# A change to a kernel

A Trainium2 kernel in Tile. Each change is traced through the code before it is run; then its result is given, and at the end why.

## The inputs

From the reference program:

~~~python
D_MODEL = 1024
BATCH = 1
SEQ = 512
DEPTH = 2
CHUNK = 64
EPS = 1e-6
CONV_W = 4
N_BRANCH = 4
BR_WIDTH = D_MODEL // 2
RG_BLOCKS = 8
RG_BLOCK = BR_WIDTH // RG_BLOCKS
RG_C = 8.0
SSD_HEAD_DIM = 64
SSD_HEADS = BR_WIDTH // SSD_HEAD_DIM
SSD_GROUPS = 2
SSD_HPG = SSD_HEADS // SSD_GROUPS
SSD_STATE = 128
SSD_XBC = BR_WIDTH + 2 * SSD_GROUPS * SSD_STATE
ML_HEADS = 4
ML_HEAD_DIM = BR_WIDTH // ML_HEADS
RET_HEADS = 4
RET_QK_DIM = 64
RET_V_DIM = BR_WIDTH // RET_HEADS
ROPE_BASE = 10000.0
IN_WIDTHS = (
    BR_WIDTH, BR_WIDTH,
    SSD_XBC, BR_WIDTH, SSD_HEADS,
    BR_WIDTH, BR_WIDTH, BR_WIDTH, BR_WIDTH, BR_WIDTH,
    ML_HEADS, ML_HEADS,
    RET_HEADS * RET_QK_DIM, RET_HEADS * RET_QK_DIM,
    BR_WIDTH, BR_WIDTH,
    N_BRANCH * D_MODEL,
)
W_IN = sum(IN_WIDTHS)
SPLIT_POINTS = tuple(int(v) for v in np.cumsum(IN_WIDTHS)[:-1])
kernel_name = 'hybrid_rglru_ssd_mlstm_retention_encoder'
_first_inputs = setup_inputs
_narrow_inputs = setup_inputs
~~~

The reference program's inputs, by name, type and shape:

~~~text
x: float32 [1, 512, 1024]
norm_g: float32 [2, 1024]
w_in: float32 [2, 1024, 10768]
a_conv_w: float32 [2, 4, 512]
a_conv_b: float32 [2, 512]
a_gate_a_w: float32 [2, 8, 64, 64]
a_gate_a_b: float32 [2, 512]
a_gate_x_w: float32 [2, 8, 64, 64]
a_gate_x_b: float32 [2, 512]
a_lambda: float32 [2, 512]
b_conv_w: float32 [2, 4, 1024]
b_conv_b: float32 [2, 1024]
b_dt_bias: float32 [2, 8]
b_a_log: float32 [2, 8]
b_d_skip: float32 [2, 8]
b_norm_g: float32 [2, 512]
c_i_bias: float32 [2, 4]
c_f_bias: float32 [2, 4]
c_norm_g: float32 [2, 512]
d_norm_g: float32 [2, 512]
w_branch: float32 [2, 4, 512, 1024]
w_out: float32 [2, 1024, 1024]
final_norm_g: float32 [1024]
~~~

## The kernel

This version passes the check below. Parts that the changes do not touch are left out, as marked.

~~~python
import math
from contextlib import ExitStack
import concourse.bass as bass
import concourse.tile as tile
from concourse import mybir
from concourse._compat import with_exitstack
F32 = mybir.dt.float32
F32R = mybir.dt.float32r
AF = mybir.ActivationFunctionType
ALU = mybir.AluOpType
AX = mybir.AxisListType
L = 2
S = 512
D = 1024
P = 128
NT = S // P
W = 512
EPS = 1e-6
KT = D // P
OFF = {}
_o = 0
for _n, _w in (("ax", 512), ("az", 512), ("xbc", 1024), ("bz", 512), ("dt", 8),
               ("cq", 512), ("ck", 512), ("cv", 512), ("co", 512), ("cz", 512),
               ("ci", 4), ("cf", 4), ("dq", 256), ("dk", 256), ("dv", 512),
               ("dz", 512), ("g", 4096)):
    OFF[_n] = _o
    _o += _w
BLOCKS = (
    [("cv", 1)]
    + [("ax", b) for b in range(2)]
    + [("xbc", b) for b in range(4)]
    + [("bz", None)]
    + [("cq", b) for b in range(2)]
    + [("ck", b) for b in range(2)]
    + [("az", b) for b in range(2)]
)
def plan():
    u = []
    def proj(name, b, w=256):
        for h in range(2):
            u.append(("in", OFF[name] + 256 * b, h))
    def merge(n):
        for b in range(4):
            proj("g", 4 * n + b)
            u.append(("br", n, 256 * b))
    def wide(*names):
        for name in names:
            for q in range(4):
                u.append(("in4", OFF[name], q))
    for name, b in BLOCKS:
        if b is None:
            wide(name)
        else:
            proj(name, b)
    merge(0)
    merge(1)
    wide("dq", "dv", "co", "cz", "dz")
    merge(2)
    merge(3)
    for q in range(4):
        u.append(("out4", 0, q))
    for b in range(2, 4):
        for h in range(2):
            u.append(("out", 256 * b, h))
    return u
PLAN = plan()
NU = len(PLAN)
WARM = 14
C_ID, C_TRI, C_MID, C_NEG, C_DE, C_CD, C_KD, C_N = (
    0, 128, 256, 384, 512, 516, 518, 522)
D_DM, D_DS, D_COS, D_SIN, D_N = 0, 512, 768, 1024, 1280
# ... lines 72 to 74 left out
def body(ctx, tc, x_in, wu, wz, ag, pp, br, fg, cst, cstd, out, xs, rows):
    nc = tc.nc
    mm, V, A, G = nc.tensor.matmul, nc.vector, nc.scalar, nc.gpsimd
    cp = ctx.enter_context(tc.tile_pool(name="cp", bufs=1))
    lp = ctx.enter_context(tc.tile_pool(name="lp", bufs=1))
    wp = ctx.enter_context(tc.tile_pool(name="wp", bufs=1))
    hp = ctx.enter_context(tc.tile_pool(name="hp", bufs=1))
    sp = ctx.enter_context(tc.tile_pool(name="sp", bufs=1))
    pm = ctx.enter_context(tc.tile_pool(name="pm", bufs=4, space=bass.MemoryType.PSUM))
    px = ctx.enter_context(tc.tile_pool(name="px", bufs=8 - 4, space=bass.MemoryType.PSUM))
    NH = 36
    NTR = 10
    NTM = 5
    uid = [0]
    def nm(s):
        uid[0] += 1
        return f"{s}_{uid[0]}"
    def heap(name, shape=(P, 512), dt=F32):
        return hp.tile(list(shape), dt, name=nm(name), tag="h", bufs=NH)
    def tran(name, shape=(P, 512), dt=F32):
        return hp.tile(list(shape), dt, name=nm(name), tag="t", bufs=NTR)
    def tmain(name, shape=(P, 512), dt=F32):
        return hp.tile(list(shape), dt, name=nm(name), tag="tm", bufs=NTM)
    def small(name, shape, bufs=2):
        return sp.tile(list(shape), F32, name=nm(name), tag=name, bufs=bufs)
    def psm(shape=(P, 512)):
        return pm.tile(list(shape), F32, name=nm("pm"), tag="pm")
    def psx(shape=(P, 512)):
        return px.tile(list(shape), F32, name=nm("px"), tag="px")
    def bc(ap, n):
        return ap.unsqueeze(len(ap.shape)).to_broadcast(list(ap.shape) + [n])
    def bc1(ap, n):
        sh = list(ap.shape)
        return ap.unsqueeze(1).to_broadcast([sh[0], n] + sh[1:])
    c = cp.tile([P, C_N], F32, name="cst_sb")
# ... lines 110 to 113 left out
    prm = [cp.tile([P, G_N], F32, name=f"pp{l}") for l in range(L)]
    brd = [cp.tile([P, 32], F32, name=f"br{l}") for l in range(L)]
    xt = {}
    def load(dst, src):
        tc.keep_in_program_order(nc.sync.dma_start(dst, src))
    def load_x(src, t, h, q=None):
        xt[t, h] = heap("x")
        tc.keep_in_program_order((q or nc.sync).dma_start(
            xt[t, h], src[t * P:(t + 1) * P, h * 512:(h + 1) * 512]))
    ones = cp.tile([P, P], F32, name="ones")
    mhalf = cp.tile([P, 4], F32, name="mhalf")
    phalf = cp.tile([P, 1], F32, name="phalf")
    ptiny = cp.tile([P, 1], F32, name="ptiny")
    pscale = cp.tile([P, 1], F32, name="pscale")
    cd = cp.tile([P, D_N], F32, name="cstd_sb")
    sD = cp.tile([P, 2, 2, P], F32, name="sD")
    ng0 = cp.tile([P, KT], F32, name="ng0")
    junk1 = cp.tile([P, 1], F32, name="junk1")
    with tc.high_priority():
        load_x(x_in, 0, 0)
        load_x(x_in, 0, 1, nc.scalar)
# ... lines 135 to 138 left out
        G.memset(mhalf, -0.5)
        warm = psx([P, P])
        for _ in range(WARM):
            mm(warm, ones, ones, start=True, stop=True)
    agw0 = heap("agw")
    def late_loads():
        load(prm[0], pp[0])
        load(c[:, P:], cst[:, P:])
        load(agw0, ag[0])
        load(cd, cstd)
        for l in range(1, L):
            load(prm[l], pp[l])
            load(brd[l], br[l:l + 1, :].to_broadcast([P, 32]))
        G.memset(sD, 0.0)
        G.memset(phalf, 0.5)
        G.memset(ptiny, 1e-17)
        G.memset(pscale, 20.0 * math.log(2.0))
    class Stream:
        def __init__(self):
            self.nxt = 0
            self.ready = {}
            self.raw = []
        def load(self):
            i = self.nxt
            self.nxt += 1
            l, r = divmod(i, NU + 2)
            with tc.high_priority():
                if r < 2:
                    n = 4 * 272
                    src = wz[l, r]
                else:
                    n = 1024
                    src = wu[l * NU + r - 2]
                if i < 2:
                    raw = wp.tile([P, n], F32, name=nm("wr"), tag=("wh", "wl")[i], bufs=4)
                else:
                    raw = wp.tile([P, n], F32, name=nm("wr"), tag="wr", bufs=3)
                load(raw, src)
                if i < 5:
                    self.raw.append(raw)
                    return
                self.split(i, raw)
        def split(self, i, raw):
            with tc.high_priority():
                n = raw.shape[1]
                hi = wp.tile([P, n], F32R, name=nm("wh"), tag="wh", bufs=4)
                lo = wp.tile([P, n], F32R, name=nm("wl"), tag="wl", bufs=4)
                h = A.copy(hi, raw)
                if i < 4:
                    fence["A"] = tc.keep_in_program_order(h)
            self.ready[i] = (hi, lo)
            if i >= 5:
                self.low(i, raw)
        def low(self, i, raw):
            with tc.high_priority():
                hi, lo = self.ready[i]
                d = V.tensor_tensor(lo, raw, hi.bitcast(F32), ALU.subtract)
                if i < 4:
                    fence["V"] = tc.keep_in_program_order(d)
        def get(self, i):
            while self.nxt < min(i + 5, L * (NU + 2)):
                self.load()
            return self.ready.pop(i)
    ws = Stream()
    upos = [0]
    def take(n):
        r = [ws.get(upos[0] + j) for j in range(n)]
        upos[0] += n
        return r
    jobs = []
    credit = [0.0]
    def pump(us):
        credit[0] = min(credit[0] + us, 6.0)
        with tc.issue_after(lastpm[0].ins):
            while jobs and credit[0] > 0:
                try:
                    credit[0] -= next(jobs[0][0]) / jobs[0][1]
                except StopIteration:
                    jobs.pop(0)
    lastpm = [None]
    def drain(job):
        while any(j[0] is job for j in jobs):
            for _ in jobs[0][0]:
                pass
            jobs.pop(0)
    def start(job, rate):
        jobs.append((job, rate))
        return job
    def mm3(ps, lh, ll, rh, rl, first, last):
        mm(ps, lh, rh, start=first, stop=False)
        mm(ps, lh, rl, start=False, stop=False)
        lastpm[0] = mm(ps, ll, rh, start=False, stop=last)
        return lastpm[0]
    def proj_T(acts, consume, nu=2):
        us = take(nu)
        for ct in range(2):
            ps = psm()
            n = 4 * nu
            for j in range(n):
                hi, lo = us[j // 4]
                o = (j % 4) * 256 + ct * P
                last = mm3(ps, hi[:, o:o + P], lo[:, o:o + P], acts[j][0], acts[j][1],
                           j == 0, j == n - 1)
            with tc.high_priority():
                consume(ct, ps)
            pump(0.65 * n)
        return last
    def proj_N(acts, consume, w=256, order=range(NT)):
        us = take(2)
        for t in order:
            ps = psm()
            for j in range(8):
                hi, lo = us[j // 4]
                o = (j % 4) * w
                s = slice(t * P, (t + 1) * P)
                mm3(ps[:, :w], acts[j][0][:, s], acts[j][1][:, s],
                    hi[:, o:o + w], lo[:, o:o + w], j == 0, j == 7)
            with tc.high_priority():
                consume(t, ps)
            pump(2.6)
    def proj_W(acts, consume):
        ps = [psm() for _ in range(NT)]
        for q in range(4):
            hi, lo = take(1)[0]
            for t in range(NT):
                s = slice(t * P, (t + 1) * P)
                for i in range(2):
                    j = 2 * q + i
                    o = slice(512 * i, 512 * i + 512)
                    mm3(ps[t], acts[j][0][:, s], acts[j][1][:, s], hi[:, o], lo[:, o], j == 0, j == 7)
                if q == 3:
                    with tc.high_priority():
                        consume(t, ps[t])
                if t % 2:
                    pump(2.6)
    def split(hi, lo, src, scale):
        A.activation(hi, src, AF.Copy, scale=scale)
        V.scalar_tensor_tensor(lo, src, scale, hi.bitcast(F32), ALU.mult, ALU.subtract)
    def pair(name):
        return heap(name + "h", dt=F32R), heap(name + "l", dt=F32R)
    def rsqrt(dst, src, mul, n):
        V.tensor_scalar(dst, src, mul, EPS, ALU.mult, ALU.add)
        G.tensor_tensor(dst, dst, mhalf[:, :n], ALU.pow)
    def transpose4(src, w=P):
        ps = psx()
        for j in range(4):
            nc.tensor.transpose(ps[:, j * P:(j + 1) * P], src[:, j * P:(j + 1) * P], ident)
        return ps
    def softplus(dst, v, shape):
# ... lines 288 to 290 left out
        V.scalar_tensor_tensor(m, v, -1.0, v, ALU.mult, ALU.max)
        A.activation(e, m, AF.Exp, scale=-1.0)
        V.tensor_scalar(m, e, 2.0, None, ALU.add)
        V.reciprocal(m, m)
# ... lines 295 to 302 left out
    def gate2(dst, z):
        A.activation(dst, z, AF.Tanh, scale=0.5)
        V.scalar_tensor_tensor(dst, dst, 1.0, z, ALU.add, ALU.mult)
    ssq = {}
    def square_sum(l, t, col, ap):
        junk = tran("sq")
        A.activation(junk[:, :ap.shape[1]], ap, AF.Square, accum_out=ssq[l][:, t, col:col + 1])
    def partial_sum(l, t):
        v = small("xp", [P, 1], 4)
        V.tensor_reduce(v, ssq[l][:, t, 0:2], AX.X, ALU.add)
        V.tensor_scalar(v, v, 1.0 / D, EPS, ALU.mult, ALU.add)
        return v
    def rstd_of(l, t, part):
        r = small("xr", [P, 1], 4)
        V.tensor_scalar(r, ssq[l][:, t, 2:3], 1.0 / D, part, ALU.mult, ALU.add)
        G.tensor_tensor(r, r, mhalf[:, :1], ALU.pow)
        return r
    def norm_scale(l, t, part):
        r = rstd_of(l, t, part)
        xn = [tmain("xn") for _ in range(2)]
        V.tensor_scalar(xn[0], xt[t, 0], r, None, ALU.mult)
        A.activation(xn[1], xt[t, 1], AF.Copy, scale=r)
        return xn
    def k4(ap):
        return ap.rearrange("p (k s) -> p k s", k=4)
    def norm_turn(l, t, xn, hn):
        for h in range(2):
            ps = transpose4(xn[h])
            o = (slice(None), slice(4 * h, 4 * h + 4), slice(t * P, (t + 1) * P))
            g = prm[l][:, G_NORM + 4 * h:G_NORM + 4 * h + 4]
            V.tensor_tensor(k4(xn[h]), k4(ps), bc(g, P), ALU.mult)
            A.copy(hn[0][o], k4(xn[h]))
            V.tensor_tensor(hn[1][o], k4(xn[h]), hn[0].bitcast(F32)[o], ALU.subtract)
    def head(hn):
        sq_ = ssq[0]
        r = {}
        xn = {}
        def squares(t):
            for h in range(2):
                junk = tran("sq")
                pin(A.activation(junk, xt[t, h], AF.Square, accum_out=sq_[:, t, 2 * h:2 * h + 1]))
        def factor(t):
            v = small("xp", [P, 1], 4)
            pin(V.tensor_scalar(v, sq_[:, t, 0:1], 1.0 / D, EPS, ALU.mult, ALU.add))
            r[t] = small("xr", [P, 1], 4)
            pin(V.tensor_scalar(r[t], sq_[:, t, 2:3], 1.0 / D, v, ALU.mult, ALU.add))
            pin(G.tensor_tensor(r[t], r[t], mhalf[:, :1], ALU.pow))
        def gains(t, h, ps):
            xn[t, h] = heap("xn") if t < 2 else tmain("xn")
            pin(V.tensor_tensor(k4(xn[t, h]), k4(ps), bc(ng0[:, 4 * h:4 * h + 4], P), ALU.mult))
        def turn0():
            dg = small("dg", [P, P], 1)
            pin(V.tensor_scalar(dg, ident, r[0], None, ALU.mult))
            pss = []
            for h in range(2):
                pss.append(psx())
                for j in range(4):
                    s = slice(j * P, (j + 1) * P)
                    pin(mm(pss[h][:, s], xt[0, h][:, s], dg, start=True, stop=True))
            return pss
        def scaled(t):
            xs_ = []
            for h in range(2):
                xs_.append(tran("xs"))
                if t == 2:
                    pin(V.tensor_scalar(xs_[h], xt[t, h], r[t], None, ALU.mult))
                else:
                    pin(A.activation(xs_[h], xt[t, h], AF.Copy, scale=r[t]))
            return xs_
        def turn(t, xs_):
            pss = []
            for h in range(2):
                pss.append(psx())
                for j in range(4):
                    s = slice(j * P, (j + 1) * P)
                    pin(nc.tensor.transpose(pss[h][:, s], xs_[h][:, s], ident))
            return pss
        def part(t, h, which):
            o = (slice(None), slice(4 * h, 4 * h + 4), slice(t * P, (t + 1) * P))
            if which == 0:
                fence["A"] = pin(A.copy(hn[0][o], k4(xn[t, h])))
            else:
                fence["V"] = pin(V.tensor_tensor(hn[1][o], k4(xn[t, h]), hn[0].bitcast(F32)[o], ALU.subtract))
        first = begin(0)
        use = first[2](0)
        bank = {}
        def plain(t, h):
            if h == 0:
                bank[t] = psm()
            for j in range(4):
                pin(mm(bank[t][:, :272], xn[t, h][:, j * P:(j + 1) * P], ws.raw[h][:, 272 * j:272 * j + 272],
                       start=h == 0 and j == 0, stop=h == 1 and j == 3))
        def three(t):
            ps = psm()[:, :272]
            s = slice(t * P, (t + 1) * P)
            for j in range(8):
                hi, lo = ws.ready[j // 4]
                o = slice((j % 4) * 272, (j % 4) * 272 + 272)
                xh, xl = hn[0][:, j, s], hn[1][:, j, s]
                pin(mm(ps, xh, hi[:, o], start=j == 0, stop=False))
                pin(mm(ps, xh, lo[:, o], start=False, stop=False))
                fence["PE"] = pin(mm(ps, xl, hi[:, o], start=False, stop=j == 7))
            return ps
# ... lines 406 to 414 left out
        for _ in range(3):
            ws.load()
        late_loads()
        def parts(t):
            for h in range(2):
                part(t, h, 0)
            for h in range(2):
                part(t, h, 1)
        squares(0)
        factor(0)
        p0 = turn0()
# ... lines 426 to 432 left out
        p1 = turn(1, scaled(1))
# ... lines 434 to 464 left out
        for _ in range(2):
# ... lines 466 to 468 left out
    def new_hn():
        return [hp.tile([P, KT, S], F32R, name=nm("hn"), tag=f"hn{j}", bufs=1) for j in range(2)]
    def load_gates(l):
        t = agw0 if l == 0 else tran("agw")
        if l > 0:
            nc.scalar.dma_start(t, ag[l])
        r = [hp.tile([P, 512], F32R, name=nm("ag"), tag="ag", bufs=2) for _ in range(2)]
        A.copy(r[0], t)
        V.tensor_tensor(r[1], t, r[0].bitcast(F32), ALU.subtract)
        return r
    def conv(ps, p, cw, cb):
        acc = heap("cv")
        A.activation(acc, ps, AF.Identity, scale=p[:, cw + 3:cw + 4], bias=p[:, cb:cb + 1])
        for k in range(1, 4):
            V.scalar_tensor_tensor(acc[:, k:], ps[:, :S - k], p[:, cw + 3 - k:cw + 4 - k],
                                   acc[:, k:], ALU.mult, ALU.add)
        return acc
# ... lines 486 to 488 left out
        for ct in range(4):
# ... lines 490 to 495 left out
        for ct in range(4):
# ... lines 497 to 510 left out
        for ct in range(4):
# ... lines 512 to 522 left out
        for ct in range(4):
            A.activation(qs[ct], qs[ct], AF.Exp, scale=-0.5, bias=pscale)
        yield 1.0
        for ct in range(4):
# ... lines 527 to 542 left out
    def small_gates(l, sm, na):
        a = lp.tile([P, NT, 12], F32, name=nm("a"), tag="a", bufs=1)
        dt_ = lp.tile([P, NT, 12], F32, name=nm("dt"), tag="dt", bufs=1)
# ... lines 546 to 549 left out
        ps = psx([P, 3, NT, 12])
# ... lines 551 to 553 left out
        ea = lp.tile([P, 2, NT, 8], F32, name=nm("ea"), tag="ea", bufs=1)
        A.activation(ea, ps[:, 0:2, :, 0:8], AF.Exp)
        fcs = lp.tile([P, 2, NT, 4], F32, name=nm("fcs"), tag="fcs", bufs=1)
        V.tensor_copy(fcs, ps[:, 0:2, :, 8:12])
        am = lp.tile([P, NT, 12], F32, name=nm("am"), tag="am", bufs=1)
# ... lines 559 to 570 left out
        for t in range(NT):
            s = slice(t * P, (t + 1) * P)
            mm(psB[:, s], a[:, t, 0:8], mid, start=True, stop=True)
            mm(psC[:, s], a[:, t, 8:12], mid, start=True, stop=True)
        rB, rC = tran("rB", [8, 512]), tran("rC", [4, 512])
        A.copy(rB, psB)
        nc.sync.dma_start(rows[l, 0:8], rB)
        V.tensor_tensor(rC, psC, mT, ALU.subtract)
        nc.sync.dma_start(rows[l, 8:12], rC)
        mk = small("mk", [4, NT, 4])
        mTv = mT.rearrange("h (t s) -> h t s", s=P)
        V.tensor_tensor(mk, mTv[:, :, P - 1:P].to_broadcast([4, NT, 4]),
                        bc1(c[0:4, C_KD:C_KD + 4], NT), ALU.mult)
        ps = psx([P, 2, NT, 4])
        mm(ps[:, 0], ones[0:4, :], mk, start=True, stop=True)
        for t in range(NT):
            nc.tensor.transpose(ps[:, 1, t, :], mT[:, t * P:(t + 1) * P], ident[0:4, 0:4])
# ... lines 588 to 592 left out
        em = lp.tile([P, NT, 4], F32, name=nm("em"), tag="em", bufs=1)
        A.activation(em, mtok, AF.Exp, scale=-1.0)
        V.tensor_tensor(fcs[:, 0], fcs[:, 0], mend[:, 0:NT, :], ALU.add)
        V.tensor_tensor(fcs[:, 0], fcs[:, 0], mtok, ALU.subtract)
        V.tensor_tensor(fcs[:, 1], fcs[:, 1], mend[:, 0:NT, :], ALU.add)
        V.tensor_tensor(fcs[:, 1], fcs[:, 1], mend[:, 1:, :], ALU.subtract)
        V.tensor_scalar(fcs, fcs, 0.0, None, ALU.min)
        A.activation(fcs, fcs, AF.Exp)
        return a, dt_, ea, fcs, am, em
    def parameters(l):
        p, b = prm[l], brd[l]
        agt = load_gates(l)
        half = lp.tile([P, 52], F32, name=nm("half"), tag="half", bufs=1)
# ... lines 606 to 609 left out
        ksp = lp.tile([P, 4], F32, name=nm("ksp"), tag="ksp", bufs=1)
# ... lines 611 to 613 left out
        km2 = lp.tile([P, 4], F32, name=nm("km2"), tag="km2", bufs=1)
        V.tensor_scalar(km2, ksp, -8.0, None, ALU.mult)
        V.tensor_scalar(ksp, ksp, 4.0, None, ALU.mult)
        na = lp.tile([P, 8], F32, name=nm("na"), tag="na", bufs=1)
# ... lines 618 to 621 left out
    def behind(e):
        return tc.issue_after(fence[e].ins)
    def begin(l):
        b = brd[l]
        sm = lp.tile([P, NT, 16], F32, name=nm("sm"), tag="sm", bufs=1)
        v1 = []
        for t in range(NT):
            v1.append(heap("v1", [P, 4, 129]))
            tc.keep_in_program_order(G.memset(v1[t][:, :, 128:129], 1.0))
        def use_v(blk):
            def f(t, ps):
                if blk == 0:
                    d = V.tensor_tensor(sm[:, t, :], ps[:, 256:272], b[:, 0:16], ALU.add)
                h = A.copy(v1[t][:, 2 * blk:2 * blk + 2, 0:128],
                           ps[:, 0:256].rearrange("p (h d) -> p h d", d=P))
                if l == 0 and blk == 0:
                    pin(d), pin(h)
                elif blk == 0:
                    fence["V"], fence["A"] = d, h
            return f
        return sm, v1, use_v
    def layer(l, hn, first=None):
        p, b = prm[l], brd[l]
        if l == 0:
            sm, v1, use_v = first
            with behind("A"), behind("V"), behind("PE"):
                ws.split(4, ws.raw[4])
                ws.low(4, ws.raw[4])
                proj_N(hn, use_v(1), order=(2, 3, 0, 1))
        else:
            sm, v1, use_v = begin(l)
            proj_N(hn, use_v(0), 272)
            proj_N(hn, use_v(1))
        with behind('A'), behind('V'):
            half, agt, ksp, km2, na = parameters(l)
        xcs = [None] * 4
        for blk in range(2):
            def use_ax(ct, ps, blk=blk):
                k = 2 * blk + ct
                xcs[k] = conv(ps, p, G_ACW + 4 * k, G_ACB + k)
            last = proj_T(hn, use_ax)
            if blk == 0:
                with tc.issue_after(last.ins):
                    a, dt_, ea, fcs, am, em = small_gates(l, sm, na)
        jA = start(branch_a(l, xcs, agt, ksp, km2), 0.3)
        hA = xcs
        xbc = [None] * 8
        for blk in range(4):
            def use_xbc(ct, ps, blk=blk):
                k = 2 * blk + ct
                acc = conv(ps, half, 4 * k, 32 + k)
                t = tmain("th")
                A.activation(t, acc, AF.Tanh)
                V.scalar_tensor_tensor(acc, t, 1.0, acc, ALU.add, ALU.mult)
                xbc[k] = acc
            proj_T(hn, use_xbc)
        def finish(y, t, yT, gcol):
            ps = transpose4(y)
            s = slice(t * P, (t + 1) * P)
            for j in range(4):
                A.activation(yT[j][:, s], ps[:, j * P:(j + 1) * P], AF.Copy,
                             scale=half[:, gcol + j:gcol + j + 1])
        zB = [heap("zB") for _ in range(NT)]
        proj_W(hn, lambda t, ps: gate2(zB[t], ps))
        yB = [None] * 4
        jB = start(branch_b(l, b, xbc, zB, am, dt_, ea, yB, finish), 1.1)
        qT, kT = [None] * 4, [None] * 4
        for blk in range(2):
            def use_q(ct, ps, blk=blk):
                k = 2 * blk + ct
                qT[k] = heap("qT")
                A.copy(qT[k], ps)
            proj_T(hn, use_q)
        for blk in range(2):
            def use_k(ct, ps, blk=blk):
                k = 2 * blk + ct
                kT[k] = heap("kT")
                A.activation(kT[k], ps, AF.Copy, scale=float(P) ** -0.5)
            proj_T(hn, use_k)
        drain(jA)
        yA = [None] * 4
        for blk in range(2):
            def use_az(ct, ps, blk=blk):
                k = 2 * blk + ct
                z = heap("yA")
                gate2(z, ps)
                V.scalar_tensor_tensor(z, z, 0.5, hA[k], ALU.mult, ALU.mult)
                yA[k] = z
            proj_T(hn, use_az)
        md = [None] * KT
        mp = [None] * KT
        def merge(n, y):
            yT = []
            for k in range(4):
                h, q = pair("y")
                A.copy(h, y[k])
                V.tensor_tensor(q, y[k], h.bitcast(F32), ALU.subtract)
                yT.append((h, q))
            for blk in range(4):
                th = [None, None]
                def use_g(ct, ps):
                    th[ct] = tmain("tg")
                    A.activation(th[ct], ps, AF.Tanh, scale=0.5)
                def use_up(ct, ps, blk=blk):
                    k = 2 * blk + ct
                    if n == 0:
                        md[k] = heap("md")
                        V.scalar_tensor_tensor(md[k], th[ct], 1.0, ps, ALU.add, ALU.mult)
                        return
                    V.scalar_tensor_tensor(th[ct], th[ct], 1.0, ps, ALU.add, ALU.mult)
                    V.tensor_tensor(md[k], md[k], th[ct], ALU.add)
                    if n == 3:
                        mp[k] = pair("mp")
                        A.activation(mp[k][0], md[k], AF.Copy, scale=0.5)
                        V.scalar_tensor_tensor(mp[k][1], md[k], 0.5, mp[k][0].bitcast(F32),
                                               ALU.mult, ALU.subtract)
                proj_T(hn, use_g)
                proj_T(yT, use_up, 1)
        merge(0, yA)
        drain(jB)
        hC = []
        jC = start(branch_c(l, qT, kT, v1, am, fcs, em, hC), 0.4)
        merge(1, yB)
        qk = [None] * NT
        cos = cd[:, D_COS:D_COS + 256].rearrange("p (j t i) -> p j t i", j=2, t=NT)
        sin = cd[:, D_SIN:D_SIN + 256].rearrange("p (j t i) -> p j t i", j=2, t=NT)
        def use_qk(t, ps):
            r = heap("qk", [P, 8, 2, 32])
            u, v = tmain("ropeu", [P, 8, 2, 32]), tmain("ropev", [P, 8, 2, 32])
            for w, f in ((u, cos), (v, sin)):
                V.tensor_tensor(w.rearrange("p (j h) e i -> p j (h e) i", j=2),
                                ps.rearrange("p (j h i) -> p j h i", j=2, i=32),
                                f[:, :, t, :].unsqueeze(2).to_broadcast([P, 2, 8, 32]), ALU.mult)
            V.tensor_tensor(r[:, :, 0, :], u[:, :, 0, :], v[:, :, 1, :], ALU.subtract)
            V.tensor_tensor(r[:, :, 1, :], v[:, :, 0, :], u[:, :, 1, :], ALU.add)
            qk[t] = r
        proj_W(hn, use_qk)
        vD = [heap("vD") for _ in range(NT)]
        proj_W(hn, lambda t, ps: A.copy(vD[t], ps))
        drain(jC)
        yDr = []
        jD = start(branch_d(qk, vD, yDr), 0.35)
        tC = [heap("tC") for _ in range(NT)]
        def use_o(t, ps):
            A.activation(tC[t], ps, AF.Tanh, scale=0.5)
            V.scalar_tensor_tensor(hC[t], tC[t], 1.0, hC[t], ALU.add, ALU.mult)
        proj_W(hn, use_o)
        proj_W(hn, lambda t, ps: gate2(tC[t], ps))
        def finish_cd(y, z, yT, mul, gcol):
            for j in range(4):
                yT[j] = heap("yC")
            for q in range(2):
                for t in (2 * q, 2 * q + 1):
                    head_norm(y[t], z[t], mul)
                    yield 1.2
                if q:
                    for t in range(2):
                        finish(y[t], t, yT, gcol)
                    yield 2.4
            yield 1.2
            for t in range(2, NT):
                finish(y[t], t, yT, gcol)
            yield 2.4
        drain(jD)
        yC = [None] * 4
        jF = start(finish_cd(hC, tC, yC, 0.25 / P, 44), 1.0)
        tD = [heap("tD") for _ in range(NT)]
        proj_W(hn, lambda t, ps: gate2(tD[t], ps))
        drain(jF)
        yD = [None] * 4
# ... lines 792 to 794 left out
        merge(3, yD)
        src = x_in if l == 0 else xs
        for t in range(NT):
            for h in range(2):
                load_x(src, t, h)
        return mp
    def head_norm(y, z, mul):
        sq = tran("sq")
        A.activation(sq, y, AF.Square)
        ss = small("hs", [P, 4])
        V.tensor_reduce(ss, sq.rearrange("p (h d) -> p h d", d=P), AX.X, ALU.add)
        r = small("hr", [P, 4])
        rsqrt(r, ss, mul, 4)
        y3 = y.rearrange("p (h d) -> p h d", d=P)
        V.tensor_tensor(y3, y3, bc(r, P), ALU.mult)
        V.tensor_tensor(y, y, z, ALU.mult)
    def spread(l, h):
        r = tran("row", [P, NT, P])
        nc.sync.dma_start(r.rearrange("p t l -> p (t l)"), rows[l, h:h + 1, :].to_broadcast([P, 512]))
        return r
    def branch_b(l, b, xbc, zB, am, dt_, ea, yB, finish):
        BT, CT = xbc[4:6], xbc[6:8]
        xd, xdt, Bt = [], [], []
        for t in range(NT):
            s = slice(t * P, (t + 1) * P)
            ps = psx()
            for j in range(4):
                nc.tensor.transpose(ps[:, j * P:(j + 1) * P], xbc[j][:, s], ident)
            v = ps.rearrange("p (h d) -> p h d", d=64)
            xdt.append(heap("xdt"))
            V.tensor_tensor(xdt[t].rearrange("p (h d) -> p h d", d=64), v, bc(dt_[:, t, 0:8], 64), ALU.mult)
            xd.append(heap("xd"))
            V.tensor_tensor(xd[t].rearrange("p (h d) -> p h d", d=64), v, bc(b[:, 24:32], 64), ALU.mult)
            if t % 2:
                yield 2.6
        for q in range(2):
            ps = psx()
            for j in range(4):
                t, g = 2 * q + j // 2, j % 2
                nc.tensor.transpose(ps[:, j * P:(j + 1) * P], BT[g][:, t * P:(t + 1) * P], ident)
            Bt.append(heap("Bt"))
            A.copy(Bt[q], ps)
        for g in range(2):
            ps = psx()
            for t in range(NT):
                s = slice(t * P, (t + 1) * P)
# ... lines 841 to 843 left out
            M = []
            dend = small("dend", [P, NT, 4])
            row = spread(l, 4 * g)
            for e in range(4):
                h = 4 * g + e
                E = heap("E", [P, NT, P])
# ... lines 850 to 911 left out
    def branch_c(l, qT, kT, v1, am, fcs, em, hC):
        Ps, Ks = [], []
        row = spread(l, 8)
        for h in range(4):
            E = tran("EC", [P, NT, P])
# ... lines 917 to 979 left out
    def branch_d(qk, vD, ys):
# ... lines 981 to 983 left out
        for t in range(NT):
            s = slice(t * P, (t + 1) * P)
            ps = psx()
            for j in range(4):
                src = qk[t].rearrange("p h e i -> p (h e i)")
                nc.tensor.transpose(ps[:, j * P:(j + 1) * P], src[:, j * P:(j + 1) * P], ident)
            for j in range(2):
                A.copy(qT[j][:, s], ps[:, j * P:(j + 1) * P])
                A.copy(kT[j][:, s], ps[:, (2 + j) * P:(3 + j) * P])
            if t < NT - 1:
                kv = qk[t][:, 4:8].rearrange("p h e i -> p h (e i)")
                V.tensor_tensor(kv, kv, bc(c[:, C_DE:C_DE + 4], 64), ALU.mult)
            kd.append(qk[t][:, 4:8])
            yield 1.0
        qs = []
        for j in range(2):
            q = heap("dqs")
            V.tensor_tensor(q.rearrange("p (t l) -> p t l", l=P), qT[j].rearrange("p (t l) -> p t l", l=P),
                            bc1(cd[:, D_DS + j * P:D_DS + (j + 1) * P], NT), ALU.mult)
            qs.append(q)
        In = []
        for g in range(2):
            ps = [psx([P, NT, P]) for _ in range(2)]
            for t in range(NT):
                s = slice(t * P, (t + 1) * P)
                for i in range(2):
                    r = slice(64 * i, 64 * i + 64)
                    mm(ps[i][:, t], kT[g][r, s], qT[g][r, s], start=True, stop=True)
            for i in range(2):
                h = 2 * g + i
                i_ = heap("In", [P, NT, P])
                V.tensor_tensor(i_, ps[i], bc1(cd[:, D_DM + h * P:D_DM + (h + 1) * P], NT), ALU.mult)
                In.append(i_)
            yield 1.4
        for t in range(NT):
            s = slice(t * P, (t + 1) * P)
            ps = psx([P, 4, P])
            for h in range(4):
                mm(ps[:, h], In[h][:, t], vD[t][:, h * P:(h + 1) * P], start=h == 0, stop=t == 0 and h == 3)
            if t > 0:
                for g in range(2):
                    mm(ps[:, 2 * g:2 * g + 2], qs[g][:, s], sD[:, g].rearrange("p i d -> p (i d)"),
                       start=False, stop=g == 1)
            if t < NT - 1:
                pst = psx([P, 2, P])
                kv = kd[t].rearrange("p h e i -> p h (e i)")
                for h in range(4):
                    r = slice(64 * (h % 2), 64 * (h % 2) + 64)
                    mm(pst[r, h // 2], kv[:, h], vD[t][:, h * P:(h + 1) * P], start=True, stop=True)
                for i in range(2):
                    r = slice(64 * i, 64 * i + 64)
                    if t == 0:
                        V.tensor_copy(sD[r, :, i], pst[r])
                    else:
                        for g in range(2):
                            V.scalar_tensor_tensor(sD[r, g, i], sD[r, g, i], c[r, C_CD + g:C_CD + g + 1],
                                                   pst[r, g], ALU.mult, ALU.add)
            y = heap("yD")
            A.copy(y, ps.rearrange("p h d -> p (h d)"))
            ys.append(y)
            yield 1.2
    ssq[0] = cp.tile([P, NT, 3], F32, name="ssq0")
    hn2 = new_hn()
    hn = [(hn2[0][:, k], hn2[1][:, k]) for k in range(KT)]
    with tc.high_priority():
        first = head(hn2)
    for l in range(L):
        mp = layer(l, hn, first)
        ssq[l + 1] = cp.tile([P, NT, 3], F32, name=f"ssq{l + 1}")
        if l + 1 < L:
            hn2 = new_hn()
            hn = [(hn2[0][:, k], hn2[1][:, k]) for k in range(KT)]
        else:
            fgt = []
            for h in range(2):
                fgt.append(hp.tile([P, 512], F32, name=nm("fgt"), tag="ag", bufs=2))
                nc.scalar.dma_start(fgt[h], fg[:, h * 512:(h + 1) * 512].to_broadcast([P, 512]))
        xo, xo1, parts, turn = {}, {}, {}, []
        def use_out0(t, ps):
            V.tensor_tensor(xt[t, 0], xt[t, 0], ps, ALU.add)
            square_sum(l + 1, t, 0, xt[t, 0])
            if l + 1 == L:
                xo[t] = heap("xo")
                V.tensor_tensor(xo[t], xt[t, 0], fgt[0], ALU.mult)
        proj_W(mp, use_out0)
        for blk in range(1, 3):
            def use_out(t, ps, blk=blk):
# ... lines 1071 to 1075 left out
                if l + 1 == L:
                    if blk == 1:
                        xo1[t] = heap("xo")
                    o = slice(256 * (blk - 1), 256 * blk)
                    V.tensor_tensor(xo1[t][:, o], x_, fgt[1][:, o], ALU.mult)
                if blk == 1:
                    parts[t] = partial_sum(l + 1, t)
                    return
                if l + 1 < L:
                    for h in range(2):
                        nc.scalar.dma_start(xs[t * P:(t + 1) * P, h * 512:(h + 1) * 512], xt[t, h])
                    turn.append((l + 1, t, norm_scale(l + 1, t, parts[t]), hn2))
                else:
                    r = rstd_of(l + 1, t, parts[t])
                    A.activation(xo[t], xo[t], AF.Copy, scale=r)
                    V.tensor_scalar(xo1[t], xo1[t], r, None, ALU.mult)
                    rows_ = slice(t * P, (t + 1) * P)
                    nc.scalar.dma_start(out[rows_, 0:512], xo[t])
                    nc.sync.dma_start(out[rows_, 512:1024], xo1[t])
            proj_N(mp, use_out)
        if turn:
            norm_turn(*turn.pop())
def _constants(np):
# ... lines 1099 to 1107 left out
    for h in range(4):
        d[:, D_DM + h * P:D_DM + (h + 1) * P] = np.where(t >= s, np.exp(lg[h] * np.maximum(t - s, 0)), 0.0)
        c[:, C_DE + h] = np.exp(lg[h] * (P - 1 - i))
        r = slice(64 * (h % 2), 64 * (h % 2) + 64)
        o = D_DS + (h // 2) * P
        d[r, o:o + P] = np.exp(lg[h] * (t + 1))
# ... lines 1114 to 1118 left out
    for j, m in ((0, 1.0), (1, 0.125)):
        for o, f in ((D_COS, np.cos), (D_SIN, np.sin)):
            d[:, o + 128 * j:o + 128 * j + 128] = (m * f(ang)).reshape(NT, P, 32).transpose(1, 0, 2).reshape(P, 128)
    return c.astype(np.float32), d.astype(np.float32)
def kernel(**inputs):
    import numpy as np
    import concourse.bacc as bacc
    from concourse.bass_utils import run_bass_kernel_spmd
    I = {k: np.asarray(v) for k, v in inputs.items()}
    w_in, w_br, w_out = I["w_in"], I["w_branch"], I["w_out"]
    def tile_k(m):
        return m.reshape(-1, P, m.shape[1]).transpose(1, 0, 2).reshape(P, -1)
    wu = np.empty((L * NU, P, 1024), np.float32)
    wz = np.empty((L, 2, P, 4 * 272), np.float32)
    for l in range(L):
        for i, u in enumerate(PLAN):
            if u[0] == "in":
                m = w_in[l, 512 * u[2]:512 * u[2] + 512, u[1]:u[1] + 256]
            elif u[0] == "in4":
                m = w_in[l, 256 * u[2]:256 * u[2] + 256, u[1]:u[1] + 512]
            elif u[0] == "out4":
                m = w_out[l, 256 * u[2]:256 * u[2] + 256, u[1]:u[1] + 512]
            elif u[0] == "br":
                m = w_br[l, u[1], :, u[2]:u[2] + 256]
            else:
                m = w_out[l, 512 * u[2]:512 * u[2] + 512, u[1]:u[1] + 256]
            wu[l * NU + i] = tile_k(m)
        for h in range(2):
            rows = w_in[l, 512 * h:512 * h + 512]
            m = np.concatenate([rows[:, OFF["cv"]:OFF["cv"] + 256], rows[:, OFF["dt"]:OFF["dt"] + 8],
                                rows[:, OFF["cf"]:OFF["cf"] + 4], rows[:, OFF["ci"]:OFF["ci"] + 4]], axis=1)
            wz[l, h] = tile_k(m)
    ag = np.zeros((L, P, 4, P), np.float32)
    ga, gx = I["a_gate_a_w"], I["a_gate_x_w"]
    for ct in range(4):
# ... lines 1154 to 1156 left out
        ag[:, 64:P, ct, 64:P] = ga[:, 2 * ct + 1]
    ag = ag.reshape(L, P, 512)
    def cols(v):
        return v.reshape(L, -1, P).transpose(0, 2, 1)
    def swapped(v):
        return np.roll(cols(v), 64, axis=1)
    def taps(v):
        return v.reshape(L, 4, -1, P).transpose(0, 3, 2, 1).reshape(L, P, -1)
    pp = np.concatenate([cols(I["norm_g"]), taps(I["a_conv_w"]), cols(I["a_conv_b"]), cols(I["a_gate_a_b"]),
                         swapped(I["a_gate_x_b"]), cols(I["a_lambda"]), taps(I["b_conv_w"]), cols(I["b_conv_b"]),
                         cols(I["b_norm_g"]), cols(I["c_norm_g"]), cols(I["d_norm_g"])], axis=2)
    br = np.concatenate([I["b_dt_bias"], I["c_f_bias"], I["c_i_bias"], I["b_a_log"], I["b_d_skip"]], axis=1)
    arrays = {
        "x": I["x"].reshape(S, D), "wu": wu, "wz": wz, "ag": ag, "pp": pp, "br": br,
        "fg": I["final_norm_g"].reshape(1, D),
    }
    arrays["cst"], arrays["cstd"] = _constants(np)
    arrays = {k: np.ascontiguousarray(v) for k, v in arrays.items()}
    nc = bacc.Bacc("TRN2", target_bir_lowering=False, num_devices=1)
    args = [nc.dram_tensor(f"in_{k}_dram", v.shape, mybir.dt.from_np(v.dtype), kind="ExternalInput").ap()
            for k, v in arrays.items()]
    o = nc.dram_tensor("out_0_dram", (S, D), F32, kind="ExternalOutput").ap()
    with tile.TileContext(nc) as tc:
        with tc.tile_pool(name="dram", bufs=1, space=bass.MemoryType.DRAM) as dp:
            xs = dp.tile([S, D], F32, name="xs")
            rows = dp.tile([L, 12, S], F32, name="rows")
            body(tc, *args, o, xs, rows)
    r = run_bass_kernel_spmd(nc, [{f"in_{k}_dram": v for k, v in arrays.items()}], core_ids=[0])
    return r.results[0]["out_0_dram"].reshape(1, S, D)
~~~

## The check

Each version is built for the chip and then run in the instruction-level simulator with its race detector on. The run must end, and the outputs must be finite and agree with the reference within bounds. A version can fail by a data race, a semaphore race, a deadlock, NaN or inf, wrong values, a read of memory that it has not written, or a refusal by the build. The simulator fills memory that was never written with NaN and refuses most reads of bytes that still belong to an earlier tile. Tile gives a tile its slot at its first write; tiles of one tag take their slots in the order in which the code first writes them, while other ready work may be reordered; a deadlock over slots is found when the kernel is built.

## Change 1, to the kernel above

~~~diff
--- before.py
+++ after.py
@@ -34,6 +34,7 @@
     + [("ck", b) for b in range(2)]
     + [("az", b) for b in range(2)]
 )
+SEVEN = (2, 3)
 def plan():
     u = []
     def proj(name, b, w=256):
@@ -41,7 +42,11 @@
             u.append(("in", OFF[name] + 256 * b, h))
     def merge(n):
         for b in range(4):
-            proj("g", 4 * n + b)
+            if n in SEVEN:
+                for h in range(2):
+                    u.append(("in7", OFF["g"] + 256 * (4 * n + b), h))
+            else:
+                proj("g", 4 * n + b)
             u.append(("br", n, 256 * b))
     def wide(*names):
         for name in names:
@@ -177,7 +182,36 @@
                 if i < 5:
                     self.raw.append(raw)
                     return
+                if r >= 2 and PLAN[r - 2][0] == "in7":
+                    self.raw.append(raw)
+                    if PLAN[r - 2][2]:
+                        self.split7(i, *self.raw[-2:])
+                    return
                 self.split(i, raw)
+        def split7(self, i, r0, r1):
+            wt = [[wp.tile([P, 2, 4, P], F32R, name=nm(k), tag=k, bufs=4) for k in ("wh", "wl")] for _ in range(3)]
+            wt.insert(0, [wp.tile([P, 1, 4, P], F32R, name=nm(k), tag=k, bufs=1) for k in ("wah", "wal")])
+            a, b = (r.rearrange("p (i k c) -> p i k c", i=2, k=4) for r in (r0, r1))
+            wa, wb, ws_, wt_ = wt
+            def high(w, s):
+                A.copy(w[0], s)
+            def low(w, s):
+                V.tensor_tensor(w[1], s, w[0].bitcast(F32), ALU.subtract)
+            high(wa, a[:, 0:1])
+            high(wb, b)
+            low(wa, a[:, 0:1])
+            low(wb, b)
+            V.tensor_tensor(b[:, 1], a[:, 1], b[:, 1], ALU.add)
+            V.tensor_tensor(a[:, 1], a[:, 0], a[:, 1], ALU.subtract)
+            V.tensor_tensor(a[:, 0], b[:, 1], a[:, 0], ALU.subtract)
+            V.tensor_tensor(b[:, 0], b[:, 0], a[:, 0], ALU.subtract)
+            high(ws_, a)
+            high(wt_, b)
+            low(ws_, a)
+            low(wt_, b)
+            part = lambda w, j: (w[0][:, j], w[1][:, j])
+            self.ready[i - 1] = dict(A11=part(wa, 0), A12=part(wb, 0), A22=part(wb, 1))
+            self.ready[i] = dict(S1=part(wt_, 1), S2=part(ws_, 0), S3=part(ws_, 1), S4=part(wt_, 0))
         def split(self, i, raw):
             with tc.high_priority():
                 n = raw.shape[1]
@@ -224,10 +258,10 @@
     def start(job, rate):
         jobs.append((job, rate))
         return job
-    def mm3(ps, lh, ll, rh, rl, first, last):
-        mm(ps, lh, rh, start=first, stop=False)
-        mm(ps, lh, rl, start=False, stop=False)
-        lastpm[0] = mm(ps, ll, rh, start=False, stop=last)
+    def mm3(ps, lh, ll, rh, rl, first, last, **kw):
+        mm(ps, lh, rh, start=first, stop=False, **kw)
+        mm(ps, lh, rl, start=False, stop=False, **kw)
+        lastpm[0] = mm(ps, ll, rh, start=False, stop=last, **kw)
         return lastpm[0]
     def proj_T(acts, consume, nu=2):
         us = take(nu)
@@ -640,7 +674,7 @@
                     fence["V"], fence["A"] = d, h
             return f
         return sm, v1, use_v
-    def layer(l, hn, first=None):
+    def layer(l, hn, hn2, first=None):
         p, b = prm[l], brd[l]
         if l == 0:
             sm, v1, use_v = first
@@ -708,6 +742,43 @@
                 V.scalar_tensor_tensor(z, z, 0.5, hA[k], ALU.mult, ALU.mult)
                 yA[k] = z
             proj_T(hn, use_az)
+        bq = {}
+        def quarter(r, s):
+            return [[hn2[j][:, 4 * r + k, 256 * s:256 * s + 256] for k in range(4)] for j in range(2)]
+        t3 = []
+        def combine():
+            B = [[(slice(None), slice(4 * r, 4 * r + 4), slice(256 * s, 256 * s + 256)) for s in range(2)]
+                 for r in range(2)]
+            for n_ in ("T1", "T2", "T4"):
+                bq[n_] = [[], []]
+            for kk in range(2):
+                f = {}
+                for r in range(2):
+                    for s in range(2):
+                        o = (slice(None), slice(4 * r + 2 * kk, 4 * r + 2 * kk + 2), slice(256 * s, 256 * s + 256))
+                        f[r, s] = heap("bq", [P, 2, 256])
+                        V.tensor_tensor(f[r, s], hn2[0].bitcast(F32)[o], hn2[1].bitcast(F32)[o], ALU.add)
+                    yield
+                for d, x, y in (((0, 0), (0, 1), (0, 0)), ((0, 1), (1, 1), (0, 1)),
+                                ((1, 1), (1, 1), (0, 0)), ((1, 0), (1, 0), (1, 1))):
+                    V.tensor_tensor(f[d], f[x], f[y], ALU.subtract)
+                yield
+                t3.append(f[0, 1])
+                for n_, d, new in (("T1", (0, 0), tran), ("T2", (1, 1), tran), ("T4", (1, 0), heap)):
+                    h, q = (new(n_, [P, 2, 256], F32R) for _ in range(2))
+                    A.copy(h, f[d])
+                    V.tensor_tensor(q, f[d], h.bitcast(F32), ALU.subtract)
+                    for k in range(2):
+                        bq[n_][0].append(h[:, k])
+                        bq[n_][1].append(q[:, k])
+                yield
+        def in_place():
+            with tc.high_priority():
+                for kk in range(2):
+                    o = (slice(None), slice(2 * kk, 2 * kk + 2), slice(256, 512))
+                    A.copy(hn2[0][o], t3[kk])
+                    V.tensor_tensor(hn2[1][o], t3[kk], hn2[0].bitcast(F32)[o], ALU.subtract)
+            bq["T3"] = quarter(0, 1)
         md = [None] * KT
         mp = [None] * KT
         def merge(n, y):
@@ -717,12 +788,15 @@
                 A.copy(h, y[k])
                 V.tensor_tensor(q, y[k], h.bitcast(F32), ALU.subtract)
                 yT.append((h, q))
+            tail = None
+            if n == SEVEN[0]:
+                in_place()
             for blk in range(4):
                 th = [None, None]
                 def use_g(ct, ps):
                     th[ct] = tmain("tg")
                     A.activation(th[ct], ps, AF.Tanh, scale=0.5)
-                def use_up(ct, ps, blk=blk):
+                def use_up(ct, ps, blk=blk, th=th):
                     k = 2 * blk + ct
                     if n == 0:
                         md[k] = heap("md")
@@ -735,8 +809,70 @@
                         A.activation(mp[k][0], md[k], AF.Copy, scale=0.5)
                         V.scalar_tensor_tensor(mp[k][1], md[k], 0.5, mp[k][0].bitcast(F32),
                                                ALU.mult, ALU.subtract)
-                proj_T(hn, use_g)
-                proj_T(yT, use_up, 1)
+                if n not in SEVEN:
+                    proj_T(hn, use_g)
+                    proj_T(yT, use_up, 1)
+                    continue
+                tail = seven(th, tail, yT, use_up)
+            if n in SEVEN:
+                tail()
+        def evac():
+            return tc.high_priority()
+        def seven(th, tail, yT, use_up):
+            w = {}
+            for d in take(2):
+                w.update(d)
+            for ct in range(2):
+                th[ct] = tmain("tg")
+            q = [t.rearrange("p (i s) -> p i s", i=2) for t in th]
+            X = psx([P, 256])
+            def product(ps, a, b, first):
+                for k in range(4):
+                    mm3(ps, w[a][0][:, k], w[a][1][:, k], bq[b][0][k], bq[b][1][k],
+                        first and k == 0, k == 3, skip_group_check=True)
+                pump(1.3)
+            product(X, "A11", "B11", True)
+            with evac():
+                A.copy(q[0][:, 0], X)
+            if tail:
+                tail()
+            product(X, "S2", "T2", False)
+            with evac():
+                A.copy(q[0][:, 1], X)
+            Y = psm([P, 2, 256])
+            product(Y[:, 0], "A12", "B21", True)
+            with evac():
+                V.tensor_tensor(q[0][:, 0], q[0][:, 0], Y[:, 0], ALU.add)
+            product(Y[:, 1], "S1", "T1", True)
+            with evac():
+                A.copy(q[1][:, 1], Y[:, 1])
+            product(X, "S3", "T3", False)
+            with evac():
+                V.tensor_tensor(q[1][:, 1], q[1][:, 1], X, ALU.add)
+            u = take(1)[0]
+            def up(ct):
+                ps = psm()
+                for j in range(4):
+                    o = j * 256 + ct * P
+                    mm3(ps, u[0][:, o:o + P], u[1][:, o:o + P], yT[j][0], yT[j][1], j == 0, j == 3)
+                return ps
+            p0 = up(0)
+            pump(2.6)
+            product(Y[:, 1], "S4", "B22", False)
+            with evac():
+                V.tensor_tensor(q[0][:, 1], q[0][:, 1], Y[:, 1], ALU.add)
+                A.activation(th[0], th[0], AF.Tanh, scale=0.5)
+                use_up(0, p0)
+            product(X, "A22", "T4", False)
+            with evac():
+                A.activation(q[1][:, 0], X, AF.Tanh, scale=0.5)
+                A.activation(q[1][:, 1], q[1][:, 1], AF.Tanh, scale=0.5)
+            def rest():
+                p1 = up(1)
+                with evac():
+                    use_up(1, p1)
+                pump(2.6)
+            return rest
         merge(0, yA)
         drain(jB)
         hC = []
@@ -761,12 +897,18 @@
         drain(jC)
         yDr = []
         jD = start(branch_d(qk, vD, yDr), 0.35)
+        steps = combine()
+        bq.update(B11=quarter(0, 0), B21=quarter(1, 0), B22=quarter(1, 1))
         tC = [heap("tC") for _ in range(NT)]
         def use_o(t, ps):
             A.activation(tC[t], ps, AF.Tanh, scale=0.5)
             V.scalar_tensor_tensor(hC[t], tC[t], 1.0, hC[t], ALU.add, ALU.mult)
         proj_W(hn, use_o)
+        for _ in range(4):
+            next(steps, None)
         proj_W(hn, lambda t, ps: gate2(tC[t], ps))
+        for _ in steps:
+            pass
         def finish_cd(y, z, yT, mul, gcol):
             for j in range(4):
                 yT[j] = heap("yC")
@@ -1048,7 +1190,7 @@
     with tc.high_priority():
         first = head(hn2)
     for l in range(L):
-        mp = layer(l, hn, first)
+        mp = layer(l, hn, hn2, first)
         ssq[l + 1] = cp.tile([P, NT, 3], F32, name=f"ssq{l + 1}")
         if l + 1 < L:
             hn2 = new_hn()
@@ -1132,6 +1274,10 @@
     wz = np.empty((L, 2, P, 4 * 272), np.float32)
     for l in range(L):
         for i, u in enumerate(PLAN):
+            if u[0] == "in7":
+                m = w_in[l, 512 * u[2]:512 * u[2] + 512, u[1]:u[1] + 256]
+                wu[l * NU + i] = m.reshape(4, P, 2, P).transpose(1, 2, 0, 3).reshape(P, 1024)
+                continue
             if u[0] == "in":
                 m = w_in[l, 512 * u[2]:512 * u[2] + 512, u[1]:u[1] + 256]
             elif u[0] == "in4":
~~~

### Trace

1. The diff, in order.
- `SEVEN = (2, 3)`: `plan()` emits "in7" units for the gate weights of merges 2 and 3. Unit counts and `NU` are unchanged.
- `Stream.load`/`split7`: pairs raw tiles (tag `wr`, 3 slots) into three tiles in each of `wh`/`wl` (4 slots), plus new tags `wah`/`wal` (1 slot, 2048 bytes each).
- `mm3`: passes keywords on.
- `layer`: takes `hn2`. `combine` uses heap tag `h` (36) and tag `t` (10). `in_place` overwrites a quarter of `hn2`.
- `merge`/`seven`: one `px` bank X, one `pm` bank Y, and two `tm` tiles per block.
- `kernel`: a new host layout for "in7".

2. Host layout. `m.reshape(4, P, 2, P).transpose(1, 2, 0, 3)` gives p, i, k, c, with i the 128-column half. The device reads `"p (i k c) -> p i k c"` with i=2, k=4. These agree. With h as the contraction half, `a[:,0]`=A11, `a[:,1]`=A21, `b[:,0]`=A12, `b[:,1]`=A22.

3. Are the weight sums right, given that they overwrite the raws? b1 = A21+A22 = S1; a1 = A11-A21 = S3; a0 = S1-A11 = S2; b0 = A12-S2 = S4. `wa` and `wb` are split before the first overwrite, and Tile tracks that write-after-read. Then `ws_` holds (S2,S3) and `wt_` holds (S4,S1). The `ready` dictionaries name part 1 of `wt_` as S1, part 0 as S4, and S2, S3 likewise. All seven names match.

4. Activation sums: f00 = B12-B11 = T1; f01 = B22-B12 = T3; f11 = B22-T1 = T2; f10 = B21-T2, the negative of the usual T4. Each line reads only values not yet replaced, or replaced as intended. For kk=0 the rows are 4r+0..1, for kk=1 4r+2..3, so the appended lists run k=0..3, as `quarter` does.

5. Products. X = A11·B11, copied to q00. X += S2T2, copied to q01. Y0 = A12·B21 added to q00 gives C11. Y1 = S1T1 goes to q11; X += S3T3, and q11+X gives C22. Y1 += S4B22, and q01+Y1 gives C12. X += A22(B21-T2) gives C21, tanh into q10. With the minus sign folded into T4 this is exact. q10 and q11 both exist before the tail reads `th[1]`.

6. Does a start flag destroy a sum in progress? The Trainium skill's PSUM page says that the first flag clears bits, not data, over the whole bank. Y0 and Y1 are 256 fp32 each, one 2 KiB bank together. Y1's start comes after the last Y0 matmul, and nothing accumulates into Y0 again, so Y0's data stays readable. The Y1 start sets the bits that S4·B22 then adds onto. X has its bank to itself and starts once. On the hardware, intermediate reads by ScalarE or VectorE are allowed when synchronised, and Tile orders same-bank accesses between engines. Each VectorE instruction here has only one PSUM input. `skip_group_check` names the reopened groups openly.

7. Stream indices. `get(i)` loads up to i+4, so asking for the first unit of a pair has already loaded the second and run `split7`. `self.raw[-2:]` is then r0, r1, because only "in7" units append after the first five. `ready[i - 1]` and `ready[i]` are popped by `take(2)`.

8. Can `wh` deadlock? Order: wb0, ws0, wt0, u0, wb1, ws1, wt1, u1, with four slots. ws0 is released after S3, wt0 after S4, wb0 after A22, u0 after the tail in the next block. So wb1, ws1, wt1 obtain slots without the tail. The next block needs only wa1 before its tail, and wa0 is freed after the first product of block 0. u1 then takes u0's slot and is needed only after S3. No cycle. For raws, r0, r1 and u fill the three `wr` slots; r0' waits for splits that compute releases. At the entry the four dz tiles free in order, ahead of wb0.

9. Tag `t`: T1 and T2 take four slots per kk, eight in all, held to the end of merge 3. Two remain, and `head_norm` needs one `sq` at a time. `branch_c` is drained before `combine`. Whether `branch_d` takes some for qT/kT is in omitted lines; its printed uses of them end with In, which runs during the co projection, before the second kk. Layer 1's requests come after these are released.

10. Heap. By rate 0.35, co's eight pumps of 2.6 cover the transposes, both In steps and two output steps. Live then: md 8, hC 4, tC 4, vD 2, qk 1, dqs 2, In 4, yD 2 = 27. Four f tiles make 31 and two T4 tiles 33, within 36. Afterwards 3 stay. By the second kk `branch_d` is done: 8+4+4+4+3 = 23, plus 4 f. With the bq total of 6, yC 4 and tD 4 the count is 34. Merge 2 with its eight pair tiles: md 8, yC 4, yD 4, tD 4, pairs 8, bq 6 = 34. In merge 3 mp grows to 16 while md shrinks: 16+1+8+4 = 29 at the last k. No excess.

11. `tm`, `pm`, `px`: at most four `th` tiles of five; Y, p0 and p1 of four; X plus a job's transpose bank of four. Does the delayed `use_up` see the right list? `th=th` and `blk=blk` bind at definition, so yes.

12. Is the quarter overwritten by `in_place` needed later? It is rows 0..3, columns 256:512, that is B12. The printed later gate products use B11, B21, B22 and T's only; dz is projected earlier, and the writes wait for its matmuls through Tile's tracking. T1..T4 were formed before. The lines around `merge(2, …)` are left out, but its plan position follows dz.

13. Space. New: 4096 bytes. Heap 36×2080 = 74880, t 20800, tm 10240, hn 32768, ag 4096, wh/wl 34816, wr 3×4352 = 13056, constants about 11200: 201856. Visible `lp` and `sp` tiles add some 2750, and the new pair makes about 208700 of about 212800. Omitted lines, those of `small_gates` and `parameters` among them, may add small tiles, so the exact total cannot be formed; the margin before them is near 4 KB.

14. Operand legality: float32r pairs are written by ScalarE/VectorE as float32r, moving width 256, stationary 128×128, no GpSimd on PSUM. Precision: one level of sums over split operands costs little beyond fp32 rounding.

15. No fault was found. The riskiest new access is the reopened accumulation in Y[:, 1] and X, closed by the bits left set by `first and k == 0`. What remains is the space margin and slots in unseen lines. The forecast is a pass.

Verdict before the run: it passes the check (chance of passing: 79 in 100).

### Result

The version passed the check. It also gave the right result on a Trainium2 chip.

## Why change 1 passed

A near version read memory that it had not written, or went out of bounds:

~~~text
RuntimeError: Attempt to read data for sbuf tensor tg_828_4354 (id: 661) accessed memory that's potentially conflicting with
  - ropev_623_3298 (line 102, id: 496)
~~~

From that version to this one:

~~~diff
--- before.py
+++ after.py
@@ -797,5 +797,5 @@
                     th[ct] = tmain("tg")
                     A.activation(th[ct], ps, AF.Tanh, scale=0.5)
-                def use_up(ct, ps, blk=blk):
+                def use_up(ct, ps, blk=blk, th=th):
                     k = 2 * blk + ct
                     if n == 0:
~~~

The weakest point is the delayed second half of each block. `rest()` is returned from `seven` and called as `tail()` inside the next block, after that block's first product (the last block's is called after the loop). By then `merge` has run `th = [None, None]`, and `seven` has put two new tiles in the list. A closure that looked up `th` at call time would use the new list. `use_up(1, p1)` reads `th[1]`, and at that point only `q[0][:, 0]` of the new pair has been written; `th[1]` has no write at all.

The line that keeps it right is `def use_up(ct, ps, blk=blk, th=th)`. The default binds the finished block's list, as `blk=blk` does for its index, and both halves of that `th[1]` have had their tanh. The near version differs only in lacking `th=th`. Its message names a `tg` tile whose bytes still conflict with `ropev`; both are tag `tm`. The message does not name the reader; likely it is this `use_up`. The deciding rule is Python's binding of free variables, from the code, together with the checker's refusal to read bytes that still belong to an earlier tile. In the old kernel the same `use_up` was called before the loop rebound `th`.

The trace in hindsight. Step 11 decided it: "`th=th` and `blk=blk` bind at definition" closes the read that broke the near version, though the trace gave it one sentence, and step 15 ranked the reopened PSUM sums as riskier. Steps 9, 10, 12 and 13 rested partly on left-out lines: `branch_d`'s qT/kT tags, the lines around `merge(2, …)`, and small tiles. Recounted, 27+4+2 gives 33 heap tiles at the first `kk`, the merge 2 sum is 34, and the space terms add to 201856. The pass settles that the build found room and no slot cycle, and that the sums are within bounds; the chip run also gave the right result.

To carry over. When a change defers a callback into a later loop trip, list each free variable the callback reads and check whether the loop rebinds it before the call. Where it does, the value must be fixed before the rebind, for example bound at definition, or the call may read the next trip's unwritten tile.
